# A change to a kernel

A Trainium2 kernel in Tile. Each change is traced through the code before it is run; then its result is given, and at the end why.

## The inputs

From the reference program:

~~~python
D_MODEL = 1024
BATCH = 1
SEQ = 512
DEPTH = 1
DEC_BATCH = 8
DEC_SEQ = 4
PAST_LEN = 4096
PAGE_SIZE = 128
D_CONV = D_MODEL
CONV_K = 31
D_RNN = 5 * D_MODEL // 4
RNN_HEADS = 16
RNN_HEAD_DIM = D_RNN // RNN_HEADS
RNN_CONV_K = 4
RG_C = 8.0
D_FF = 4 * D_MODEL
D_PLE = 256
LN_EPS = 1e-5
DN_ALPHA = (2.0 * DEPTH) ** 0.25
DN_BETA = (8.0 * DEPTH) ** -0.25
OFF_A_VAL = 0
OFF_A_GATE = OFF_A_VAL + D_CONV
OFF_B_X = OFF_A_GATE + D_CONV
OFF_B_GATE = OFF_B_X + D_RNN
OFF_G_A = OFF_B_GATE + D_RNN
OFF_G_B = OFF_G_A + D_MODEL
D_IN = OFF_G_B + D_MODEL
kernel_name = 'conformer_rglru_hybrid_step'
~~~

The reference program's inputs, by name, type and shape:

~~~text
x_prompt: float32 [1, 512, 1024]
x_sample: float32 [8, 4, 1024]
state_conv_a: float32 [1, 8, 30, 1024]
state_conv_b: float32 [1, 8, 3, 1280]
state_h: float32 [1, 8, 1280]
p_prompt: float32 [1, 1, 512, 256]
p_sample: float32 [1, 8, 4, 256]
w_in: float32 [1, 1024, 6656]
w_dw_a: float32 [1, 31, 1024]
b_dw_a: float32 [1, 1024]
ln_a_g: float32 [1, 1024]
ln_a_b: float32 [1, 1024]
w_proj_a: float32 [1, 1024, 1024]
w_dw_b: float32 [1, 4, 1280]
b_dw_b: float32 [1, 1280]
w_rg_a: float32 [1, 16, 80, 80]
b_rg_a: float32 [1, 16, 80]
w_rg_x: float32 [1, 16, 80, 80]
b_rg_x: float32 [1, 16, 80]
rg_lam: float32 [1, 1280]
w_proj_b: float32 [1, 1280, 1024]
w_out: float32 [1, 1024, 1024]
ln1_g: float32 [1, 1024]
ln1_b: float32 [1, 1024]
w_ff1: float32 [1, 1024, 4096]
w_ff2: float32 [1, 4096, 1024]
w_ple_gate: float32 [1, 1024, 1024]
w_ple_proj: float32 [1, 256, 1024]
ln2_g: float32 [1, 1024]
ln2_b: float32 [1, 1024]
~~~

## The kernel

This version passes the check below.

~~~python
import heapq
from contextlib import ExitStack
import concourse.bass as bass
import concourse.tile as tile
from concourse import mybir
from concourse.masks import make_identity
from concourse._compat import with_exitstack
F32 = mybir.dt.float32
F32R = mybir.dt.float32r
AF = mybir.ActivationFunctionType
OP = mybir.AluOpType
AX = mybir.AxisListType
P = 128
SEQ, NB, NS = 512, 8, 4
T = SEQ + NB * NS
D, DR, DFF, DPLE = 1024, 1280, 4096, 256
HEADS, HD = 16, 80
CK, RK = 31, 4
EPS = 1e-5
ALPHA = 2.0 ** 0.25
PB = 256
HALVES = ((256, 288), (0, 256))
SLOTS = 71
RAW_BUFS = 3
SPLIT_BUFS = 4
LOAD_AHEAD = 4
HI_AHEAD = 3
LO_AHEAD = 2
LEAD = 0.5
CONV_FIRST = 8.0
CONV_STEP = 13.0
LNA = 57
HB_AT = (36.0, 48.0)
HB_STEP = (0.8, 0.8)
class Timed:
    def __init__(self, eng):
        self.eng, self.t = eng, 0.0
    def __getattr__(self, name):
        fn = getattr(self.eng, name)
        def call(out, *args, **kw):
            n = 1
            for d in (args[0] if name == "tensor_reduce" else out).shape[1:]:
                n *= d
            rate = {"reciprocal": 6.4, "tensor_copy": 0.55, "tensor_scalar": 0.6, "memset": 0.3}.get(name, 1.04)
            self.t += (0.02 if name == "memset" else 0.09) + n * rate / 1000.0
            return fn(out, *args, **kw)
        return call
@with_exitstack
def tile_hybrid_step(ctx: ExitStack, tc: tile.TileContext, I, O):
    nc = tc.nc
    ctx.enter_context(tc.manual_schedule())
    cpool = ctx.enter_context(tc.tile_pool(name="const", bufs=1))
    apool = ctx.enter_context(tc.tile_pool(name="act", bufs=SLOTS))
    wpool = ctx.enter_context(tc.tile_pool(name="wts", bufs=1))
    ppool = ctx.enter_context(tc.tile_pool(name="psum", bufs=1, space=bass.MemoryType.PSUM))
    def act(name, dt=F32):
        return apool.tile([P, T], dt, tag="act", name=name)
    def mm_psum(name):
        return ppool.tile([P, 1024], F32, tag="mm", name=name, bufs=3)
    def misc_psum(name):
        return ppool.tile([P, 512], F32, tag="misc", name=name, bufs=2)
    def tok(ps):
        return ps[:, PB:PB + T]
    def tokh(ps, h):
        o, n = HALVES[h]
        return ps[:, PB + o:PB + o + n]
    def cols(t, h):
        o, n = HALVES[h]
        return t[:, o:o + n]
    V, S, G = Timed(nc.vector), nc.scalar, nc.gpsimd
    pe = {"t": 0.0}
    ident = cpool.tile([P, P], F32, name="ident")
    make_identity(nc, ident)
    ones = cpool.tile([P, P], F32R, name="ones")
    eps_t = cpool.tile([P, 1], F32, name="eps_t")
    G.memset(eps_t, EPS)
    ones_f = cpool.tile([P, P], F32, name="ones_f")
    G.memset(ones_f, 1.0 / D)
    S.activation(ones, ones_f, AF.Copy)
    specs = []
    def w_spec(w, row0, nk, col0, ncol):
        src = w[row0:row0 + nk * P, col0:col0 + ncol].rearrange("(k p) m -> p k m", p=P)
        def load(raw):
            nc.sync.dma_start(raw[:, :nk * ncol].rearrange("p (k m) -> p k m", k=nk), src)
        specs.append((load, nk * ncol))
    KT_M0 = (0, 0, 1, 2, 3)
    KT_N = (2, 3, 3, 3, 2)
    KT_BASE = (0, 256, 640, 0, 384)
    def rg_spec(w, g, part):
        kts = (0, 1, 2) if part == 0 else (3, 4)
        used = sum(KT_N[k] for k in kts) * P
        def load(raw):
            G.memset(raw[:, :used], 0.0)
            for hh in range(8):
                lo_r, hi_r = hh * HD, hh * HD + HD
                for kt in kts:
                    a, b = max(lo_r, kt * P), min(hi_r, kt * P + P)
                    if a >= b:
                        continue
                    c0 = KT_BASE[kt] + hh * HD - KT_M0[kt] * P
                    nc.sync.dma_start(raw[a - kt * P:b - kt * P, c0:c0 + HD],
                                      w[g * 8 + hh, a - lo_r:b - lo_r, :])
        specs.append((load, used))
    raws, his, splits = {}, {}, {}
    state = {"next": 0, "loaded": 0, "hi": 0, "lo": 0, "done": 0}
    def load_raw():
        j = state["loaded"]
        raws[j] = wpool.tile([P, 1024], F32, tag="raw", name=f"raw{j}", bufs=RAW_BUFS)
        specs[j][0](raws[j])
        state["loaded"] += 1
    def split_hi():
        j = state["hi"]
        n = specs[j][1]
        his[j] = wpool.tile([P, 1024], F32R, tag="hi", name=f"hi{j}", bufs=SPLIT_BUFS)
        S.activation(his[j][:, :n], raws[j][:, :n], AF.Copy)
        state["hi"] += 1
    def split_lo():
        j = state["lo"]
        n = specs[j][1]
        lo = wpool.tile([P, 1024], F32R, tag="lo", name=f"lo{j}", bufs=SPLIT_BUFS)
        hi, raw = his.pop(j), raws.pop(j)
        V.tensor_sub(lo[:, :n], raw[:, :n], hi[:, :n].bitcast(F32))
        splits[j] = (hi, lo)
        state["lo"] += 1
    def advance(i):
        n = len(specs)
        while state["loaded"] < min(n, i + LOAD_AHEAD + 1):
            load_raw()
        while state["hi"] < min(n, i + HI_AHEAD + 1, state["done"] + SPLIT_BUFS):
            split_hi()
        while state["lo"] < min(state["hi"], i + LO_AHEAD + 1):
            split_lo()
    def next_chunk():
        i = state["next"]
        state["next"] += 1
        need(i)
        if i:
            advance(i)
        return splits.pop(i)
    def done(n=1):
        state["done"] += n
        advance(state["next"] - 1)
    beside = []
    count = [0]
    def put(deadline, ready, fn):
        heapq.heappush(beside, (deadline, count[0], pe["t"] + ready, fn))
        count[0] += 1
    def chain(deadline, ready, *lists):
        for k in range(max(len(q) for q in lists)):
            for q in lists:
                if k < len(q):
                    put(deadline, ready, q[k])
    def pop(ok):
        for i, it in enumerate(sorted(beside)):
            if ok(it):
                beside.remove(it)
                heapq.heapify(beside)
                it[3]()
                return True
        return False
    def need(chunk):
        while pop(lambda it: it[0] <= chunk):
            pass
    def fill(lead=None):
        while V.t < pe["t"] + (LEAD if lead is None else lead):
            if not pop(lambda it: it[2] <= pe["t"]):
                V.t = pe["t"]
                return
    def mm(ps, w, c0, a, start, stop, halves=(0, 1)):
        passes = ((w[0], a[0]), (w[0], a[1]), (w[1], a[0]))
        for pi, (ww, aa) in enumerate(passes):
            for h in halves:
                nc.tensor.matmul(tokh(ps, h), ww[:, c0:c0 + P], cols(aa, h),
                                 start=start and pi == 0, stop=stop and pi == 2)
                pe["t"] += HALVES[h][1] / 2400.0
    def plan(w, rows, col0, npair):
        for p in range(npair):
            for r in range(0, rows, 4 * P):
                w_spec(w, r, min(4, (rows - r) // P), col0 + 256 * p, 256)
    def pair(acts, mt0, evac, between=None, nkt=None):
        nkt = nkt or len(acts)
        pss = [mm_psum(f"ps{state['next']}_{j}") for j in range(2)]
        for k0 in range(0, nkt, 4):
            w = next_chunk()
            nk = min(4, nkt - k0)
            for j in range(2):
                for k in range(nk):
                    mm(pss[j], w, k * 256 + j * P, acts[k0 + k], k0 + k == 0, k0 + k == nkt - 1)
                if between is not None and k0 == 0 and j == 0:
                    between()
                fill()
                if k0 + nk == nkt:
                    evac(mt0 + j, pss[j], None)
            state["done"] += 1
    def quad_halves(acts, mt0, evac, between=None):
        nkt = len(acts)
        chunks = []
        nch = nkt // 4
        for h in range(2):
            for j in range(4):
                if h == 0 and j % 2 == 0:
                    for _ in range(nch):
                        chunks.append(next_chunk())
                ps = mm_psum(f"psq{state['next']}_{h}_{j}")
                for k in range(nkt):
                    mm(ps, chunks[(j // 2) * nch + k // 4], (k % 4) * 256 + (j % 2) * P, acts[k],
                       k == 0, k == nkt - 1, halves=(h,))
                fill()
                evac(mt0 + j, ps, h)
                if h == 1 and j % 2:
                    done(nch)
                if between is not None:
                    between(h, j)
    def split_act(src, name, hi_eng=None, lo_eng=None):
        hi, lo = act(name + "h", F32R), act(name + "l", F32R)
        S.activation(hi, src, AF.Copy)
        (lo_eng or V).tensor_sub(lo, src, hi.bitcast(F32))
        return hi, lo
    w_in = I["w_in"][0]
    for p in range(4):
        plan(w_in, D, 1024 + 256 * p, 1)
        plan(w_in, D, 256 * p, 1)
    plan(w_in, D, 2048, 3)
    plan(w_in, D, 3328, 3)
    def plan_rg(g):
        for w in ("w_rg_x", "w_rg_a"):
            for part in range(2):
                rg_spec(I[w][0], g, part)
    RG_AT = [len(specs)]
    plan_rg(0)
    plan(w_in, D, 2048 + 768, 2)
    plan(w_in, D, 3328 + 768, 2)
    RG_AT.append(len(specs))
    plan_rg(1)
    plan(w_in, D, 5632, 4)
    plan(I["w_proj_b"][0], DR, 0, 4)
    plan(w_in, D, 4608, 4)
    plan(I["w_proj_a"][0], D, 0, 4)
    OUT_AT = len(specs)
    plan(I["w_out"][0], D, 0, 4)
    for j in range(2):
        w_spec(I["w_ple_proj"][0], 0, 2, 512 * j, 512)
    plan(I["w_ple_gate"][0], D, 0, 4)
    ff_order = [(1, 0), (1, 1), (2, 0), (1, 2), (2, 1), (1, 3), (2, 2), (2, 3)]
    for kind, q in ff_order:
        if kind == 1:
            plan(I["w_ff1"][0], D, 1024 * q, 4)
        else:
            for p in range(4):
                for r in range(2):
                    w_spec(I["w_ff2"][0], 1024 * q + 512 * r, 4, 256 * p, 256)
    xp = I["x_prompt"][0]
    xs = I["x_sample"].rearrange("b t d -> (b t) d")
    xst = {}
    def load_x(half):
        for t in range(5):
            s = act(f"xst{t}_{half}")
            src = xp[P * t:P * t + P] if t < 4 else xs
            nr = P if t < 4 else NB * NS
            nc.sync.dma_start(s[:nr, :512], src[:, 512 * half:512 * half + 512])
            xst[t, half] = s
    def transpose_in(srcs, name):
        ps = mm_psum(name)
        for t, (s, nr) in enumerate(srcs):
            nc.tensor.transpose(ps[:, PB + P * t:PB + P * t + nr], s, ident[:nr, :nr])
        return ps
    x = []
    def transpose_x(cts):
        for ct in cts:
            o = P * (ct % 4)
            ps = transpose_in([(xst[t, ct // 4][:(P if t < 4 else 32), o:o + P], P if t < 4 else 32)
                               for t in range(5)], f"xt{ct}")
            x.append(split_act(tok(ps), f"x{ct}"))
    load_x(0)
    load_raw()
    load_x(1)
    load_raw()
    load_raw()
    transpose_x(range(4))
    split_hi()
    split_lo()
    transpose_x(range(4, 6))
    names_a = ("b_dw_a", "ln_a_g", "ln_a_b", "ln1_g", "ln1_b", "ln2_g", "ln2_b")
    NA = CK + len(names_a)
    par_a = cpool.tile([P, 8, NA], F32, name="par_a")
    ctx_a = [apool.tile([P, 2, NB, CK - 1 + NS], F32, tag="act", name=f"ctx_a{j}") for j in range(4)]
    NR_ = RK + 4 + NB + NB * (RK - 1)
    par_r = cpool.tile([P, 10, NR_], F32, name="par_r")
    ctx_b = cpool.tile([P, 10, NB, RK - 1 + NS], F32, name="ctx_b")
    c2 = cpool.tile([P, 10], F32, name="c2")
    nc4 = cpool.tile([P, 10], F32, name="nc4")
    ag = cpool.tile([P, 8], F32, name="ag")
    ab = cpool.tile([P, 8], F32, name="ab")
    hl = cpool.tile([P, 10, 32], F32, name="hl")
    def A(name, ct):
        j = CK + names_a.index(name)
        return par_a[:, ct, j:j + 1]
    R_OFF = {"b_dw_b": RK, "b_rg_a": RK + 1, "b_rg_x": RK + 2, "rg_lam": RK + 3}
    def R(name, ct):
        j = R_OFF[name]
        return par_r[:, ct, j:j + 1]
    stage = {}
    def load_params():
        ra = [act(f"ra{j}") for j in range(2)]
        for j in range(2):
            c = slice(512 * j, 512 * j + 512)
            nc.sync.dma_start(ra[j][:CK, :512], I["w_dw_a"][0][:, c])
            for i, nm in enumerate(names_a):
                nc.sync.dma_start(ra[j][CK + i:CK + i + 1, :512], I[nm][:, c])
        rr = [act(f"rr{j}") for j in range(3)]
        for j in range(3):
            w = min(512, DR - 512 * j)
            c = slice(512 * j, 512 * j + w)
            nc.sync.dma_start(rr[j][:RK, :w], I["w_dw_b"][0][:, c])
            for nm, r in R_OFF.items():
                src = I[nm].rearrange("o h d -> o (h d)") if nm.startswith("b_rg") else I[nm]
                nc.sync.dma_start(rr[j][r:r + 1, :w], src[:, c])
            nc.sync.dma_start(rr[j][RK + 4:RK + 12, :w], I["state_h"][0][:, c])
            nc.sync.dma_start(rr[j][RK + 12:NR_, :w], I["state_conv_b"][0].rearrange("b r d -> (b r) d")[:, c])
        sa_rows = I["state_conv_a"][0].rearrange("b r d -> (b r) d")
        for q in range(2):
            for j in range(2):
                s = act(f"sst{q}_{j}")
                nc.sync.dma_start(s[:120, :512], sa_rows[120 * q:120 * q + 120, 512 * j:512 * j + 512])
                stage[q, j] = s
        stage["ra"], stage["rr"] = ra, rr
    def transpose_params():
        ra, rr = stage["ra"], stage["rr"]
        ps = misc_psum("ppa")
        for ct in range(8):
            nc.tensor.transpose(ps[:, NA * ct:NA * ct + NA], ra[ct // 4][:NA, P * (ct % 4):P * (ct % 4) + P],
                                ident[:NA, :NA])
        V.tensor_copy(par_a.rearrange("p a b -> p (a b)"), ps[:, :8 * NA])
        ps = misc_psum("ppr")
        for ct in range(10):
            nc.tensor.transpose(ps[:, NR_ * ct:NR_ * ct + NR_], rr[ct // 4][:NR_, P * (ct % 4):P * (ct % 4) + P],
                                ident[:NR_, :NR_])
        V.tensor_copy(par_r.rearrange("p a b -> p (a b)"), ps[:, :10 * NR_])
        G.tensor_copy(ctx_b[:, :, :, 0:RK - 1],
                      par_r[:, :, RK + 12:NR_].rearrange("p c (b r) -> p c b r", r=RK - 1))
    def transpose_states():
        for q in range(2):
            for j in range(2):
                ps = misc_psum(f"pst{q}{j}")
                for c in range(4):
                    nc.tensor.transpose(ps[:, 120 * c:120 * c + 120], stage[q, j][:120, P * c:P * c + P],
                                        ident[:120, :120])
                for c in range(2):
                    S.activation(ctx_a[2 * j + c][:, :, 4 * q:4 * q + 4, 0:CK - 1],
                                 ps[:, 240 * c:240 * c + 240].rearrange("p (c b r) -> p c b r", c=2, r=CK - 1),
                                 AF.Copy)
    def param_math():
        lam = par_r[:, :, RK + 3]
        def small(n):
            return cpool.tile([P, 10], F32, name=n)
        nl, al, e, d, z, z2, s = (small(n) for n in ("nl", "al", "e", "d", "z", "z2", "s"))
        V.tensor_scalar(nl, lam, -1.0, None, op0=OP.mult)
        V.tensor_max(al, lam, nl)
        S.activation(e, al, AF.Exp, scale=-1.0)
        V.tensor_scalar(d, e, 2.0, None, op0=OP.add)
        V.reciprocal(d, d)
        V.tensor_mul(z, e, d)
        V.tensor_mul(z2, z, z)
        V.tensor_scalar(s, z2, 1.0 / 19.0, 1.0 / 17.0, op0=OP.mult, op1=OP.add)
        for k in (15, 13, 11, 9, 7, 5, 3, 1):
            V.tensor_mul(s, s, z2)
            V.tensor_scalar(s, s, 1.0 / k, None, op0=OP.add)
        V.tensor_mul(s, s, z)
        V.tensor_scalar(nl, nl, 0.0, None, op0=OP.max)
        V.scalar_tensor_tensor(s, s, 2.0, nl, op0=OP.mult, op1=OP.add)
        V.tensor_scalar(c2, s, 4.0, None, op0=OP.mult)
        V.tensor_scalar(nc4, s, -8.0, None, op0=OP.mult)
        V.tensor_scalar(ag, par_a[:, :, CK + 3], ALPHA, None, op0=OP.mult)
        V.tensor_scalar(ab, par_a[:, :, CK + 4], ALPHA, None, op0=OP.mult)
    class Norm:
        def __init__(self, name, tiles, total):
            self.n, self.t, self.total = name, tiles, total
            self.mu, self.rs = {}, {}
            self.v = None
            self.s2 = None
            self.sq = {}
        def mean_prep(self, h):
            if self.s2 is None:
                self.s2 = (act(self.n + "sh", F32R), act(self.n + "sl", F32R))
            S.activation(cols(self.s2[0], h), cols(self.total, h), AF.Copy)
            V.tensor_sub(cols(self.s2[1], h), cols(self.total, h), cols(self.s2[0], h).bitcast(F32))
        def _mm(self, pair_, h, nm):
            ps = misc_psum(self.n + nm + str(h))
            o, n = HALVES[h]
            for i in range(2):
                nc.tensor.matmul(ps[:, :n], ones, cols(pair_[i], h), start=i == 0, stop=i == 1)
            return ps[:, :n]
        def mean_mm(self, h):
            self.mu[h] = self._mm(self.s2, h, "mu")
        def center(self, h, ct):
            if self.v is None:
                self.v = act(self.n + "v")
            d = cols(self.t[ct], h)
            V.tensor_sub(d, d, self.mu[h])
            if ct == 0:
                S.activation(cols(self.v, h), d, AF.Square)
            else:
                if (ct, "sq") not in self.sq:
                    self.sq[ct, "sq"] = act(f"{self.n}sq{ct}")
                S.activation(cols(self.sq[ct, "sq"], h), d, AF.Square)
        def add_sq(self, h, ct):
            if ct:
                V.tensor_add(cols(self.v, h), cols(self.v, h), cols(self.sq[ct, "sq"], h))
        def var_prep(self, h):
            S.activation(cols(self.s2[0], h), cols(self.v, h), AF.Copy)
            V.tensor_sub(cols(self.s2[1], h), cols(self.v, h), cols(self.s2[0], h).bitcast(F32))
        def var_mm(self, h):
            ps = self._mm(self.s2, h, "va")
            S.activation(cols(self.v, h), ps, AF.Sqrt, bias=eps_t)
            V.reciprocal(cols(self.v, h), cols(self.v, h))
        def norm(self, h, ct, eng=None):
            d = cols(self.t[ct], h)
            (eng or V).tensor_mul(d, d, cols(self.v, h))
    sg, u, ca = [None] * 8, [None] * 8, [None] * 8
    sum_a = [None]
    out_a = {}
    todo = []
    def evac_gate_a(mt, ps, h):
        sg[mt] = act(f"sg{mt}")
        S.activation(sg[mt], tok(ps), AF.Sigmoid)
    def evac_val_a(mt, ps, h):
        u[mt] = act(f"u{mt}")
        V.tensor_mul(u[mt], tok(ps), sg[mt])
        sg[mt] = None
        for c in range(2):
            V.transpose(st_u[:, c, mt, :], u[mt][:, SEQ - 32 + 32 * c:SEQ + 32 * c])
        G.tensor_copy(ctx_a[mt // 2][:, mt % 2, :, CK - 1:], u[mt][:, SEQ:].rearrange("p (b t) -> p b t", t=NS))
        todo.append(lambda: queue_conv_a(mt))
        if mt > 1:
            while todo:
                todo.pop(0)()
    conv_steps = []
    def queue_conv_a(ct):
        def wk(k):
            return par_a[:, ct, k:k + 1]
        prod = {}
        def products():
            for t in range(NS):
                if t % 2 == 0:
                    prod[t // 2] = apool.tile([P, NB, 2, CK], F32, tag="act", name=f"prod{ct}_{t}")
                G.tensor_mul(prod[t // 2][:, :, t % 2, :], ctx_a[ct // 2][:, ct % 2, :, t:t + CK],
                             par_a[:, ct, 0:CK].unsqueeze(1).to_broadcast([P, NB, CK]))
        def reduce(t):
            cv = conv_s[:, ct, :].rearrange("p (b t) -> p b t", t=NS)
            V.tensor_reduce(cv[:, :, 2 * t:2 * t + 2], prod[t], op=OP.add, axis=AX.X)
        def first():
            ca[ct] = act(f"ca{ct}")
            S.activation(ca[ct][:, :SEQ], u[ct][:, :SEQ], AF.Identity, scale=wk(CK - 1), bias=A("b_dw_a", ct))
            S.activation(ca[ct][:, SEQ:], conv_s[:, ct, :], AF.Identity, bias=A("b_dw_a", ct))
        def tap(k):
            s = CK - 1 - k
            V.scalar_tensor_tensor(ca[ct][:, s:SEQ], u[ct][:, :SEQ - s], wk(k), ca[ct][:, s:SEQ],
                                   op0=OP.mult, op1=OP.add)
        def last():
            if ct == 0:
                sum_a[0] = act("sum_a")
                V.tensor_copy(sum_a[0], ca[ct])
            else:
                G.tensor_add(sum_a[0], sum_a[0], ca[ct])
        t = CONV_FIRST + CONV_STEP * (ct // 2)
        products()
        chain(6 + 2.2 * ct, 4.0, [lambda t=t: reduce(t) for t in range(2)])
        conv_steps.append((first, [lambda k=k: tap(k) for k in range(CK - 1)] + [last]))
        if ct % 2:
            for f, _ in conv_steps[-2:]:
                put(t, 9.0, f)
            chain(t, 12.0, conv_steps[-2][1], conv_steps[-1][1])
    conv_s = cpool.tile([P, 8, NB * NS], F32, name="conv_s")
    st_u = apool.tile([P, 2, 8, 32], F32, tag="act", name="st_u")
    def blocks(w, q, nt):
        return w.rearrange("r (c k i) -> r c k i", k=4, i=32)[:, :, q, :]
    def state_a():
        for q in range(4):
            put(21 + q, 6.0 * q, lambda q=q: store_a(q))
    def store_a(q):
            nc.sync.dma_start(blocks(O[2][0, 0], q, 8), st_u[32 * q + 2:32 * q + 32, 0])
            nc.sync.dma_start(O[5][0, :, CK - 1 - NS:, :].rearrange("b t (c k i) -> b t c k i", k=4, i=32)[:, :, :, q],
                              st_u[32 * q:32 * q + 32, 1])
    def start_rest():
        transpose_x(range(6, 8))
        advance(0)
    load_params()
    for p in range(4):
        pair(x, 2 * p, evac_gate_a, between=start_rest if p == 0 else None, nkt=8)
        pair(x, 2 * p, evac_val_a)
        if p == 0:
            transpose_params()
            param_math()
            transpose_states()
            while todo:
                todo.pop(0)()
    def state_ctx():
        nc.sync.dma_start(O[5][0, :, 0:CK - 1 - NS, :], I["state_conv_a"][0, :, NS:CK - 1, :])
    put(20, 8.0, state_a)
    put(30, 40.0, state_ctx)
    bx, cb, cbs, gate, hb = [None] * 10, [None] * 10, [None] * 10, [None] * 10, [None] * 10
    stb = {}
    conv_b_steps, conv_b_due = [], []
    def evac_bx(mt, ps, h):
        bx[mt] = act(f"bx{mt}")
        S.activation(bx[mt], tok(ps), AF.Copy)
        G.tensor_copy(ctx_b[:, mt, :, RK - 1:], bx[mt][:, SEQ:].rearrange("p (b t) -> p b t", t=NS))
        G.tensor_copy(tb[:, mt, 0:3], bx[mt][:, SEQ - 3:SEQ])
        G.tensor_copy(tb[:, mt, 3:27].rearrange("p (b t) -> p b t", t=3),
                      bx[mt][:, SEQ:].rearrange("p (b t) -> p b t", t=NS)[:, :, 1:])
        conv_b(mt, 0)
        dl = RG_AT[mt // 5] - (4 if mt % 5 < 3 else 2) - (2 if mt < 5 else 0)
        conv_b_steps.append([lambda k=k: conv_tap_b(mt, k) for k in range(RK - 1)]
                            + [lambda: conv_b(mt, 2), lambda: put(dl + 2, 1.5, lambda: split_cb(mt))])
        if mt % 2:
            chain(min(dl, conv_b_due[-1]), 2.5, conv_b_steps[-2], conv_b_steps[-1])
        conv_b_due.append(dl)
    def split_cb(ct):
        hi = act(f"cb{ct}h", F32R)
        S.activation(hi, cb[ct], AF.Copy)
        def rest():
            lo = act(f"cb{ct}l", F32R)
            V.tensor_sub(lo, cb[ct], hi.bitcast(F32))
            cbs[ct] = (hi, lo)
        put(RG_AT[ct // 5] - 1, 1.0, rest)
    def conv_tap_b(ct, k):
        s = RK - 1 - k
        V.scalar_tensor_tensor(cb[ct][:, s:SEQ], bx[ct][:, :SEQ - s], par_r[:, ct, k:k + 1], cb[ct][:, s:SEQ],
                               op0=OP.mult, op1=OP.add)
    def conv_b(ct, step):
        def wk(k):
            return par_r[:, ct, k:k + 1]
        if step == 0:
            cb[ct] = act(f"cb{ct}")
            S.activation(cb[ct][:, :SEQ], bx[ct][:, :SEQ], AF.Identity, scale=wk(RK - 1), bias=R("b_dw_b", ct))
        elif step == 2:
            c = cb[ct][:, SEQ:].rearrange("p (b t) -> p b t", t=NS)
            V.tensor_scalar(c, ctx_b[:, ct, :, 0:NS], wk(0), R("b_dw_b", ct), op0=OP.mult, op1=OP.add)
            for k in range(1, RK):
                V.scalar_tensor_tensor(c, ctx_b[:, ct, :, k:k + NS], wk(k), c, op0=OP.mult, op1=OP.add)
    tb = apool.tile([P, 10, 32], F32, tag="act", name="tb")
    st_b = apool.tile([P, 10, 32], F32, tag="act", name="st_b")
    G.memset(tb, 0.0)
    G.memset(hl, 0.0)
    def state_b():
        V.transpose(st_b.rearrange("p a b -> p (a b)"), tb.rearrange("p a b -> p (a b)"))
        put(99, 6.0, store_b)
    def store_b():
        rows = O[6][0].rearrange("b r d -> (b r) d")
        for q in range(4):
            nc.sync.dma_start(blocks(O[3][0, 0], q, 10), st_b[32 * q:32 * q + 3])
            nc.sync.dma_start(blocks(rows, q, 10), st_b[32 * q + 3:32 * q + 27])
    for p in range(3):
        pair(x, 2 * p, evac_bx)
    def evac_bgate(mt, ps, h):
        gate[mt] = act(f"gate{mt}")
        S.activation(gate[mt], tok(ps), AF.Gelu_apprx_tanh)
    for p in range(3):
        pair(x, 2 * p, evac_bgate)
    th, sq, aa, gg = ([None] * 10 for _ in range(4))
    def rg_group(g):
        b0 = 5 * g
        def prod(mt, w, isx):
            ps = mm_psum(f"rg{g}_{mt}_{isx}")
            kts = [k for k in range(5) if KT_M0[k] <= mt < KT_M0[k] + KT_N[k]]
            for k in kts:
                c0 = KT_BASE[k] + (mt - KT_M0[k]) * P
                mm(ps, w[0 if k < 3 else 1], c0, cbs[b0 + k], k == kts[0], k == kts[-1])
            ct = b0 + mt
            if not isx:
                th[ct] = act(f"th{ct}")
                S.activation(th[ct], tok(ps), AF.Sigmoid, bias=R("b_rg_a", ct))
            else:
                gg[ct] = act(f"gg{ct}")
                S.activation(gg[ct], tok(ps), AF.Sigmoid, bias=R("b_rg_x", ct))
                G.tensor_mul(gg[ct], gg[ct], cb[ct])
            fill()
        def decay_act(mt):
            ct = b0 + mt
            aa[ct] = act(f"aa{ct}")
            S.activation(aa[ct], th[ct], AF.Exp, scale=nc4[:, ct:ct + 1])
            S.activation(th[ct], th[ct], AF.Tanh, scale=c2[:, ct:ct + 1])
        def roots(mt):
            ct = b0 + mt
            sq[ct] = act(f"sq{ct}")
            S.activation(sq[ct], th[ct], AF.Sqrt)
        def finish(ct, dl):
            hi = act(f"hb{ct}h", F32R)
            S.activation(hi, gate[ct], AF.Copy)
            def rest():
                lo = act(f"hb{ct}l", F32R)
                V.tensor_sub(lo, gate[ct], hi.bitcast(F32))
                hb[ct] = (hi, lo)
            put(dl, 1.0, rest)
        def scan(mt, dl):
            ct = b0 + mt
            t8 = cpool.tile([P, NB], F32, tag="t8", name=f"t8_{ct}", bufs=2)
            a0 = aa[ct][:, SEQ::NS]
            def last():
                V.tensor_tensor_scan(sq[ct], aa[ct], gg[ct], 0.0, op0=OP.mult, op1=OP.add)
                G.tensor_copy(hl[:, ct, 0:9], sq[ct][:, SEQ - 1::NS])
                G.tensor_mul(gate[ct], gate[ct], sq[ct])
                put(dl, 3.0, lambda: finish(ct, dl))
            return [
                lambda: V.scalar_tensor_tensor(aa[ct], aa[ct], 1.0, th[ct], op0=OP.add, op1=OP.mult),
                lambda: V.scalar_tensor_tensor(sq[ct], aa[ct], -2.0, sq[ct], op0=OP.add, op1=OP.mult),
                lambda: V.memset(sq[ct][:, 0:1], -1.0),
                lambda: V.tensor_scalar(aa[ct], aa[ct], -1.0, 1.0, op0=OP.mult, op1=OP.add),
                lambda: V.scalar_tensor_tensor(gg[ct], gg[ct], -1.0, sq[ct], op0=OP.mult, op1=OP.mult),
                lambda: V.tensor_mul(t8, a0, par_r[:, ct, RK + 4:RK + 12]),
                lambda: V.tensor_add(gg[ct][:, SEQ::NS], gg[ct][:, SEQ::NS], t8),
                lambda: V.memset(a0, 0.0),
                last]
        for isx in (1, 0):
            w = [next_chunk(), next_chunk()]
            for mt in range(5):
                prod(mt, w, isx)
                if mt > 2:
                    done()
        for mt in range(5):
            decay_act(mt)
        for mt in range(5):
            roots(mt)
        for mts in ((0, 1), (2, 3), (4,)):
            dl = HB_AT[g] + mts[0] * HB_STEP[g]
            chain(dl, 11.0 + 0.5 * mts[0], *[scan(mt, dl) for mt in mts])
    rg_group(0)
    for p in range(3, 5):
        pair(x, 2 * p, evac_bx)
    put(36, 6.0, state_b)
    for p in range(3, 5):
        pair(x, 2 * p, evac_bgate)
    rg_group(1)
    lna = Norm("lna", ca, None)
    cas = [None] * 8
    def lna_center():
        lna.total = None
        seq = [(h, ct) for ct in range(8) for h in range(2)]
        for i, (h, ct) in enumerate(seq):
            put(LNA + 1 + 0.3 * i, 1.5, lambda h=h, ct=ct: lna.center(h, ct))
            if i:
                put(LNA + 1.2 + 0.3 * i, 1.5, lambda h=seq[i - 1][0], ct=seq[i - 1][1]: lna.add_sq(h, ct))
        put(LNA + 6, 1.5, lambda: lna.add_sq(1, 7))
    def lna_out(ct):
        V.tensor_mul(ca[ct], ca[ct], lna.v)
        y, s = act(f"lay{ct}"), act(f"las{ct}")
        S.activation(y, ca[ct], AF.Identity, scale=A("ln_a_g", ct), bias=A("ln_a_b", ct))
        S.activation(s, y, AF.Sigmoid)
        G.tensor_mul(y, y, s)
        def hi_part():
            hi = act(f"cas{ct}h", F32R)
            S.activation(hi, y, AF.Copy)
            def rest():
                lo = act(f"cas{ct}l", F32R)
                V.tensor_sub(lo, y, hi.bitcast(F32))
                cas[ct] = (hi, lo)
            put(LNA + 14.9, 1.5, rest)
        put(LNA + 14.5, 3.5, hi_part)
    sb = [None] * 8
    def evac_gb(mt, ps, h):
        sb[mt] = act(f"sb{mt}")
        S.activation(sb[mt], tok(ps), AF.Sigmoid)
    for p in range(4):
        pair(x, 2 * p, evac_gb)
    def evac_projb(mt, ps, h):
        V.tensor_mul(sb[mt], tok(ps), sb[mt])
    def state_h():
        st_h = apool.tile([P, 10, 32], F32, tag="act", name="st_h")
        V.transpose(st_h.rearrange("p a b -> p (a b)"), hl.rearrange("p a b -> p (a b)"))
        def store():
            for q in range(4):
                nc.sync.dma_start(blocks(O[4][0], q, 10), st_h[32 * q:32 * q + 1])
                nc.sync.dma_start(blocks(O[7][0], q, 10), st_h[32 * q + 1:32 * q + 9])
        put(99, 5.0, store)
    put(60, 10.0, state_h)
    for p in range(4):
        pair(hb, 2 * p, evac_projb, nkt=10)
        if p == 1:
            need(LNA)
            lna.total = sum_a[0]
            for h in range(2):
                lna.mean_prep(h)
        if p == 2:
            for h in range(2):
                lna.mean_mm(h)
            lna_center()
    hb = None
    sa = [None] * 8
    def evac_ga(mt, ps, h):
        sa[mt] = act(f"sa{mt}")
        S.activation(sa[mt], tok(ps), AF.Sigmoid)
    pair(x, 0, evac_ga)
    need(LNA + 8)
    for h in range(2):
        lna.var_prep(h)
    pair(x, 2, evac_ga)
    for h in range(2):
        lna.var_mm(h)
    for ct in range(8):
        put(LNA + 10 + 0.6 * ct, 5.0, lambda ct=ct: lna_out(ct))
    for p in range(2, 4):
        pair(x, 2 * p, evac_ga)
    mix = [None] * 8
    def evac_proja(mt, ps, h):
        V.tensor_mul(sa[mt], tok(ps), sa[mt])
        G.tensor_add(sa[mt], sa[mt], sb[mt])
        def hi_part():
            hi = act(f"mix{mt}h", F32R)
            S.activation(hi, sa[mt], AF.Copy)
            def rest():
                lo = act(f"mix{mt}l", F32R)
                V.tensor_sub(lo, sa[mt], hi.bitcast(F32))
                mix[mt] = (hi, lo)
            put(OUT_AT + mt // 4 - 0.5, 0.6, rest)
        put(OUT_AT + mt // 4 - 0.7, 1.5, hi_part)
    for p in range(4):
        pair(cas, 2 * p, evac_proja)
    cas = ca = None
    res = [None] * 8
    sum1 = act("sum1")
    def evac_out(mt, ps, h):
        hs = (0, 1) if h is None else (h,)
        if res[mt] is None:
            res[mt] = act(f"res{mt}")
        for hh in hs if h is not None else (None,):
            r = res[mt] if hh is None else cols(res[mt], hh)
            pp_ = tok(ps) if hh is None else tokh(ps, hh)
            xh = x[mt][0] if hh is None else cols(x[mt][0], hh)
            xl = x[mt][1] if hh is None else cols(x[mt][1], hh)
            st = sum1 if hh is None else cols(sum1, hh)
            V.scalar_tensor_tensor(r, xh.bitcast(F32), ALPHA, pp_, op0=OP.mult, op1=OP.add)
            V.scalar_tensor_tensor(r, xl.bitcast(F32), ALPHA, r, op0=OP.mult, op1=OP.add)
            if mt == 0:
                G.tensor_copy(st, r)
            else:
                V.tensor_add(st, st, r)
    pst, pin = [], []
    ppr = I["p_prompt"][0, 0]
    psm = I["p_sample"][0].rearrange("b t d -> (b t) d")
    for t in range(5):
        s = act(f"pst{t}")
        nr = P if t < 4 else 32
        nc.sync.dma_start(s[:nr, :DPLE], ppr[P * t:P * t + P] if t < 4 else psm)
        pst.append(s)
    pair(mix, 0, evac_out, nkt=8)
    pair(mix, 2, evac_out)
    for ct in range(2):
        ps = transpose_in([(pst[t][:(P if t < 4 else 32), P * ct:P * ct + P], P if t < 4 else 32)
                           for t in range(5)], f"pt{ct}")
        pin.append(split_act(tok(ps), f"p{ct}"))
    ln1 = Norm("ln1", res, sum1)
    x1 = [(act(f"x1h{c}", F32R), act(f"x1l{c}", F32R)) for c in range(8)]
    def center(n, h, cts):
        for ct in cts:
            n.center(h, ct)
            if ct:
                n.add_sq(h, ct - 1)
        if cts[-1] == 7:
            n.add_sq(h, 7)
    def between1(h, j):
        if h == 0 and j == 3:
            ln1.mean_prep(0)
        if h == 1 and j == 0:
            ln1.mean_mm(0)
            center(ln1, 0, range(0, 3))
        if h == 1 and j == 1:
            center(ln1, 0, range(3, 6))
        if h == 1 and j == 2:
            center(ln1, 0, range(6, 8))
            ln1.var_prep(0)
    quad_halves(mix, 4, evac_out, between1)
    ln1.var_mm(0)
    ln1.mean_prep(1)
    def finish1(h):
        def lo(ct):
            V.tensor_sub(cols(x1[ct][1], h), cols(res[ct], h), cols(x1[ct][0], h).bitcast(F32))
        for ct in range(8):
            ln1.norm(h, ct)
            r = cols(res[ct], h)
            S.activation(r, r, AF.Identity, scale=A("ln1_g", ct), bias=A("ln1_b", ct))
            S.activation(cols(x1[ct][0], h), r, AF.Copy)
            if ct > 1:
                lo(ct - 2)
        lo(6)
        lo(7)
    pp = [None] * 8
    for j in range(2):
        w = next_chunk()
        for c in range(4):
            ps = mm_psum(f"pps{j}_{c}")
            for k in range(2):
                mm(ps, w, k * 512 + c * P, pin[k], k == 0, k == 1)
            if j == 0 and c == 0:
                finish1(0)
                ln1.mean_mm(1)
            if j == 0 and c == 2:
                center(ln1, 1, range(8))
                ln1.var_prep(1)
            pp[4 * j + c] = act(f"pp{4 * j + c}")
            S.activation(pp[4 * j + c], tok(ps), AF.Copy)
        done()
    acc = [act(f"acc{c}") for c in range(8)]
    def evac_ple(mt, ps, h):
        sel = (lambda q: q) if h is None else (lambda q: cols(q, h))
        a = sel(acc[mt])
        S.activation(a, tok(ps) if h is None else tokh(ps, h), AF.Sigmoid)
        V.tensor_mul(a, a, sel(pp[mt]))
        for part in x1[mt]:
            V.scalar_tensor_tensor(a, sel(part).bitcast(F32), ALPHA, a, op0=OP.mult, op1=OP.add)
    def between2(h, j):
        if h == 0 and j == 0:
            ln1.var_mm(1)
            finish1(1)
    quad_halves(x1, 0, evac_ple, between2)
    for p in range(2, 4):
        pair(x1, 2 * p, evac_ple)
    res = pp = None
    hid = {}
    def evac_ff1(q):
        hid[q] = [None] * 8
        def f(mt, ps, h):
            t = act(f"ff{q}_{mt}")
            S.activation(t, tok(ps), AF.Relu)
            S.activation(t, t, AF.Square)
            hid[q][mt] = split_act(t, f"hid{q}_{mt}")
        return f
    def evac_ff2(mt, ps, h):
        a = acc[mt] if h is None else cols(acc[mt], h)
        V.tensor_add(a, a, tok(ps) if h is None else tokh(ps, h))
    yp = O[0][0]
    ys = O[1].rearrange("b t d -> (b t) d")
    rows = {}
    stats = {}
    def turn(ps, t, cts, c0):
        nr = P if t < 4 else 32
        for ct in cts:
            nc.tensor.transpose(ps[:nr, c0 + P * (ct % 4):c0 + P * (ct % 4) + P],
                                acc[ct][:, P * t:P * t + nr], ident)
        return ps[:nr, c0:c0 + 512]
    def row_stats(t, j, ps):
        nr = P if t < 4 else 32
        if t not in stats:
            stats[t] = (cpool.tile([P, 2, 6], F32, tag="bn", name=f"bn{t}", bufs=3),
                        cpool.tile([P, 2], F32, tag="mv", name=f"mv{t}", bufs=3))
        V.bn_stats(stats[t][0][:nr, j, :], ps)
    def row_scale(t):
        nr = P if t < 4 else 32
        bn, mv = stats[t]
        V.bn_aggr(mv[:nr], bn[:nr])
        S.activation(mv[:nr, 1:2], mv[:nr, 1:2], AF.Sqrt, bias=eps_t[:nr])
        V.reciprocal(mv[:nr, 1:2], mv[:nr, 1:2])
    def row_out(t, j, ps):
        nr = P if t < 4 else 32
        mv = stats[t][1]
        c = slice(512 * j, 512 * j + 512)
        y = act(f"y{t}_{j}")[:nr, :512]
        V.scalar_tensor_tensor(y, ps, mv[:nr, 0:1], rows["g"][:nr, c], op0=OP.subtract, op1=OP.mult)
        V.scalar_tensor_tensor(y, y, mv[:nr, 1:2], rows["b"][:nr, c], op0=OP.mult, op1=OP.add)
        nc.sync.dma_start((yp[P * t:P * t + P] if t < 4 else ys)[:, c], y)
    def tile_out(t):
        ps = mm_psum(f"yo{t}")
        parts = [turn(ps, t, range(4 * j, 4 * j + 4), 512 * j) for j in range(2)]
        for j in range(2):
            row_stats(t, j, parts[j])
        row_scale(t)
        for j in range(2):
            row_out(t, j, parts[j])
    early = {}
    def between3(h, j):
        if h == 0 and j == 0:
            for nm in ("g", "b"):
                rows[nm] = wpool.tile([P, D], F32, tag="raw", name=f"rows_{nm}", bufs=RAW_BUFS)
                nc.sync.dma_start(rows[nm], I["ln2_" + nm].to_broadcast([P, D]))
        if h == 0 and j == 2:
            for t in (0, 1):
                early[t] = turn(misc_psum(f"ye{t}"), t, range(4), 0)
        if h == 1 and j < 3:
            tile_out((4, 2, 3)[j])
    for kind, q in ff_order:
        if kind == 1:
            e = evac_ff1(q)
            for p in range(4):
                pair(x1, 2 * p, e)
        elif q < 3:
            for p in range(4):
                pair(hid[q], 2 * p, evac_ff2)
            hid[q] = None
        else:
            for p in range(2):
                pair(hid[q], 2 * p, evac_ff2)
            quad_halves(hid[q], 4, evac_ff2, between3)
    for t in (0, 1):
        row_stats(t, 0, early[t])
    ps = mm_psum("yo01")
    late = [turn(ps, t, range(4, 8), 512 * t) for t in (0, 1)]
    for t in (0, 1):
        row_stats(t, 1, late[t])
        row_scale(t)
    for t in (0, 1):
        row_out(t, 0, early[t])
        row_out(t, 1, late[t])
_INS = ["x_prompt", "x_sample", "state_conv_a", "state_conv_b", "state_h", "p_prompt", "p_sample",
        "w_in", "w_dw_a", "b_dw_a", "ln_a_g", "ln_a_b", "w_proj_a", "w_dw_b", "b_dw_b", "w_rg_a", "b_rg_a",
        "w_rg_x", "b_rg_x", "rg_lam", "w_proj_b", "w_out", "ln1_g", "ln1_b", "w_ff1", "w_ff2",
        "w_ple_gate", "w_ple_proj", "ln2_g", "ln2_b"]
_OUTS = [(1, 512, 1024), (8, 4, 1024), (1, 1, 30, 1024), (1, 1, 3, 1280), (1, 1, 1280),
         (1, 8, 30, 1024), (1, 8, 3, 1280), (1, 8, 1280)]
def kernel(**inputs):
    import numpy as _np
    import concourse.bacc as _bacc
    from concourse.bass_utils import run_bass_kernel_spmd as _run
    nc = _bacc.Bacc("TRN2", target_bir_lowering=False, num_devices=1)
    arrays, ins = {}, {}
    for name in _INS:
        a = _np.ascontiguousarray(inputs[name])
        arrays[f"in_{name}_dram"] = a
        ins[name] = nc.dram_tensor(f"in_{name}_dram", a.shape, F32, kind="ExternalInput").ap()
    outs = [nc.dram_tensor(f"out_{i}_dram", s, F32, kind="ExternalOutput").ap() for i, s in enumerate(_OUTS)]
    with tile.TileContext(nc) as tc:
        tile_hybrid_step(tc, ins, outs)
    r = _run(nc, [arrays], core_ids=[0])
    return tuple(r.results[0][f"out_{i}_dram"] for i in range(len(_OUTS)))
~~~

## The check

Each version is built for the chip and then run in the instruction-level simulator with its race detector on. The run must end, and the outputs must be finite and agree with the reference within bounds. A version can fail by a data race, a semaphore race, a deadlock, NaN or inf, wrong values, a read of memory that it has not written, or a refusal by the build. The simulator fills memory that was never written with NaN and refuses most reads of bytes that still belong to an earlier tile. Tile gives a tile its slot at its first write; tiles of one tag take their slots in the order in which the code first writes them, while other ready work may be reordered; a deadlock over slots is found when the kernel is built.

## Change 1, to the kernel above

~~~diff
--- before.py
+++ after.py
@@ -1,4 +1,4 @@
-import heapq
+import bisect
 from contextlib import ExitStack
 import concourse.bass as bass
 import concourse.tile as tile
@@ -142,24 +142,23 @@
         advance(state["next"] - 1)
     beside = []
     count = [0]
-    def put(deadline, ready, fn):
-        heapq.heappush(beside, (deadline, count[0], pe["t"] + ready, fn))
+    def put(order, ready, fn, due=None):
+        bisect.insort(beside, (order, count[0], pe["t"] + ready, order if due is None else due, fn))
         count[0] += 1
-    def chain(deadline, ready, *lists):
+    def chain(order, ready, *lists, due=None):
         for k in range(max(len(q) for q in lists)):
             for q in lists:
                 if k < len(q):
-                    put(deadline, ready, q[k])
+                    put(order, ready, q[k], due)
     def pop(ok):
-        for i, it in enumerate(sorted(beside)):
+        for i, it in enumerate(beside):
             if ok(it):
-                beside.remove(it)
-                heapq.heapify(beside)
-                it[3]()
+                del beside[i]
+                it[4]()
                 return True
         return False
     def need(chunk):
-        while pop(lambda it: it[0] <= chunk):
+        while pop(lambda it: it[3] <= chunk):
             pass
     def fill(lead=None):
         while V.t < pe["t"] + (LEAD if lead is None else lead):
@@ -233,6 +232,7 @@
     RG_AT.append(len(specs))
     plan_rg(1)
     plan(w_in, D, 5632, 4)
+    PROJ_B = len(specs)
     plan(I["w_proj_b"][0], DR, 0, 4)
     plan(w_in, D, 4608, 4)
     plan(I["w_proj_a"][0], D, 0, 4)
@@ -468,8 +468,8 @@
         conv_steps.append((first, [lambda k=k: tap(k) for k in range(CK - 1)] + [last]))
         if ct % 2:
             for f, _ in conv_steps[-2:]:
-                put(t, 9.0, f)
-            chain(t, 12.0, conv_steps[-2][1], conv_steps[-1][1])
+                put(t, 9.0, f, LNA)
+            chain(t, 12.0, conv_steps[-2][1], conv_steps[-1][1], due=LNA)
     conv_s = cpool.tile([P, 8, NB * NS], F32, name="conv_s")
     st_u = apool.tile([P, 2, 8, 32], F32, tag="act", name="st_u")
     def blocks(w, q, nt):
@@ -584,15 +584,15 @@
             ct = b0 + mt
             sq[ct] = act(f"sq{ct}")
             S.activation(sq[ct], th[ct], AF.Sqrt)
-        def finish(ct, dl):
+        def finish(ct, dl, due):
             hi = act(f"hb{ct}h", F32R)
             S.activation(hi, gate[ct], AF.Copy)
             def rest():
                 lo = act(f"hb{ct}l", F32R)
                 V.tensor_sub(lo, gate[ct], hi.bitcast(F32))
                 hb[ct] = (hi, lo)
-            put(dl, 1.0, rest)
-        def scan(mt, dl):
+            put(dl, 1.0, rest, due)
+        def scan(mt, dl, due):
             ct = b0 + mt
             t8 = cpool.tile([P, NB], F32, tag="t8", name=f"t8_{ct}", bufs=2)
             a0 = aa[ct][:, SEQ::NS]
@@ -600,7 +600,7 @@
                 V.tensor_tensor_scan(sq[ct], aa[ct], gg[ct], 0.0, op0=OP.mult, op1=OP.add)
                 G.tensor_copy(hl[:, ct, 0:9], sq[ct][:, SEQ - 1::NS])
                 G.tensor_mul(gate[ct], gate[ct], sq[ct])
-                put(dl, 3.0, lambda: finish(ct, dl))
+                put(dl, 3.0, lambda: finish(ct, dl, due), due)
             return [
                 lambda: V.scalar_tensor_tensor(aa[ct], aa[ct], 1.0, th[ct], op0=OP.add, op1=OP.mult),
                 lambda: V.scalar_tensor_tensor(sq[ct], aa[ct], -2.0, sq[ct], op0=OP.add, op1=OP.mult),
@@ -623,7 +623,8 @@
             roots(mt)
         for mts in ((0, 1), (2, 3), (4,)):
             dl = HB_AT[g] + mts[0] * HB_STEP[g]
-            chain(dl, 11.0 + 0.5 * mts[0], *[scan(mt, dl) for mt in mts])
+            due = PROJ_B + (1 if g else -4)
+            chain(dl, 11.0 + 0.5 * mts[0], *[scan(mt, dl, due) for mt in mts], due=due)
     rg_group(0)
     for p in range(3, 5):
         pair(x, 2 * p, evac_bx)
~~~

### Trace

1. Diff, hunk by hunk.
   - `heapq` becomes `bisect`. Queue items are now `(order, count, ready, due, fn)`, `pop` runs `it[4]()`, and `need` tests `it[3]`.
   - `PROJ_B = len(specs)` is recorded before the proj_b plan.
   - Conv `first`/`tap`/`last` keep orders 8, 21, 34, 47 but get due `LNA` = 57. Tiles: `u`, `ca`, `sum_a` of tag "act".
   - `scan`/`finish`/`rest` of the RG groups keep `HB_AT` orders but get due `PROJ_B - 4` (g=0) or `PROJ_B + 1` (g=1). Tiles: `th`, `sq`, `aa`, `gg`, `gate`, `hb`, all of tag "act", and `t8`.
   - No instruction, PSUM bank or operand changes. Only emission order moves.

2. Queue mechanics. `count` is unique, so a tuple comparison never reaches `due` or `fn`. `pop` deletes index i before running the callback and returns immediately, so insertions by the callback do not disturb the loop. With `due=None`, `due` equals `order`, which is the old rule. Closed.

3. Chunk numbers. Val/gate A take 16 chunks, bx 16–21, bgate 22–27, RG group 0 28–31, bx 32–35, bgate 36–39, RG group 1 40–43, gb 44–51. So `PROJ_B` = 52, group 0 is due at 48 and group 1 at 53. proj_b occupies 52–63.

4. Is `hb` filled before use? `pair(hb, 0)` reads acts 0–3 in chunk 52 and acts 4–7 in chunk 53. `next_chunk` runs `need(i)` before the matmuls, and `need` loops until nothing due remains, including nested `finish` and `rest`, which carry the same due. Group 0 (ct 0–4) is complete at 48, and group 1 (ct 5–9) by `need(53)`. Closed.

5. Does `lna` read `ca` too early? `need(LNA)` runs before `mean_prep`, and chunk 57 itself forces due 57. Could `first` read `conv_s` before `reduce`? For ct 2–7 the reduces have orders 10.4–21.4, below their `first` orders 21, 34, 47. For ct 1 (8.2 against 8) the emission up to chunk 8 is unchanged by the diff, because no removed forcing occurs earlier. `state_h` (order 60, ready +10) becomes ready only after chunk 53's need. Closed.

6. Slots of tag "act": 71. Question: what stays live when forcing is delayed? Conv costs the same either way: a ct holds `u` before its `first`, `u` and `ca` during, and `ca` after. For eight cts that is 8, plus 2 for a pair in progress, plus `sum_a`.
   A group 0 ct differs. Before its scan it holds `th`, `sq`, `aa`, `gg` and `gate`, five slots. Afterwards it holds two (`hb` hi and lo). Unscanned, group 0 holds 25 instead of 10. The old orders 36, 37.6, 39.2 forced all of that by chunk 40; now only `fill` can do so before 48.

7. Does `fill` reach the scans before chunk 40? `fill` pops the lowest ready order, and conv orders 8, 21, 34 (ct 0–5) come before 36. Count the kernel's own clocks.
   - PE: a full chunk is 24 products × 544/2400 = 5.44 us. Chunk 6 starts at 32.64. Chunk 28 starts at 152.3; group 0 takes 26 products × 0.227 × 3 = 17.7 us, ending at 170.0; eight more chunks bring chunk 40 to 213.5.
   - V: at pe 32.64 the reduces of ct 0 and 1 are popped, the taps are not ready (33.76), and `V.t` is set to 32.64. From there ready taps always exist, so `V.t` tracks pe to about +1.
   - Budget: about 182 us to chunk 40.
   - Forced V work in that span: lo splits 8–42, about 39.2 us; six `u` evacuations with transposes, 5.4; twelve reduces, 7.3; ten bx columns at 3.0 each (three taps, the small steps, the lo split), 30; ct 0's `last` and `state_b`, 0.8. Sum about 82.7, leaving about 99 us.
   - Taps: per ct, 30 ops over 14895 elements × 1.04 ns plus 30 × 0.09 = 18.2 us. Six cts need 109 us.
   So conv pair (4, 5) is still unfinished at chunk 40, and no group 0 scan step has been popped.

8. Correction check: could the forced work be overstated by enough to finish two cts' scans? Ten more microseconds are needed for the taps, then 6.6 us for an interleaved pair of scans. Group 1 itself lasts 17.7 us with about 4 us of lo splits, so scans (0, 1) end only around or after the group's products. The margin exceeds the rounding in step 7.

9. Count live slots at the opening of group 1:
   - `x` hi/lo: 16, read later by gb, ga and out.
   - `ca` 0–5: 6; `u` 4, 5 in progress: 2; `u` 6, 7: 2; `sum_a`: 1. Total 11.
   - `st_b`: 1, since `store_b` has order 99 behind the backlog.
   - Group 0: 25.
   - Group 1: `gate` 5, `cb` 5, `cbs` hi/lo 10. Total 20.
   Sum 73 against 71, before the first `gg` of group 1 adds one and the `th` tiles follow. With group 0 at 10 here, as in the old order, the sum would be 58.

10. Is it only a wait? The next releases are `u` 4/5, after the remaining taps on V, then the group 0 scans. Those V instructions are emitted after the blocked writes. `split_cb` for ct 8, 9 is due at 40, and its `rest` writes `cbs` lo on V: if that write lacks a slot, V stops ahead of the very taps that would release one. If S blocks on a `gate` or `hi` write instead, the later `split_hi` of chunk 43 sits behind it on S. The V `split_lo` of chunk 43, emitted at group 1's second `next_chunk`, waits on that, again ahead of most of the taps. The kernel runs under `tc.manual_schedule()`, so each engine issues its instructions in the order written and neither steps past. The cycle closes.

11. Other places: `t8` has two slots; each chain uses at most two at once and orders do not mix groups. PSUM use is unchanged. Both close.

12. Forecast: values and ordering hold, but delaying group 0's scans to 48 leaves 25 slots held while group 1 opens, beyond 71, with the releasing instructions behind the blocked ones. The build should report a slot deadlock. The remaining doubt is the time estimate of step 7.

Verdict before the run: it deadlocks (chance of passing: 13 in 100).

### Result

The version deadlocked.

~~~text
DeadlockException: Deadlock detected!
Tile raw45_3155 (needed by I-3156, InstDMACopy from kernel.py::84) is waiting for a slot of tag 'raw' of pool 'wts' (bufs=3); all of that tag's slots are held by raw42_3007, raw43_3074, raw44_3149.
Tile cb9h_3145 (needed by I-3146, InstActivation from kernel.py::520) is waiting for a slot of tag 'act' of pool 'act' (bufs=71); all of that tag's slots are held by aa0_2532, aa1_2535, aa2_2538, aa3_2541, aa4_2544, ca0_713, ca1_716, ca2_1508, ca3_1511, ca4_2457, ca5_2460, cb5_1835, cb5h_2987, cb5l_3068, cb6_2663, cb6h_3003, cb6l_3070, cb7_2698, cb7h_3005, cb7l_3072, cb8_2801, cb8h_3141, cb8l_3143, cb9_2836, gate0_1957, gate1_1983, gate2_2105, gate3_2134, gate4_2255, gate5_2284, gate6_2952, gate7_2983, gate8_3109, gate9_3139, gg0_2309, gg1_2331, gg2_2355, gg3_2380, gg4_2402, sq0_2547, sq1_2549 [cut]
Tile rg1_3_1_3222 (needed by I-3223, InstMatmult from kernel.py::172) is waiting for a slot of tag 'mm' of pool 'psum' (bufs=3); all of that tag's slots are held by rg1_0_1_3159, rg1_1_1_3175, rg1_2_1_3197.
If the tiles on a line above must be live at the same time, raise bufs= for their tag or give some of them another tag.
  line 920, in kernel: with tile.TileContext(nc) as tc:
~~~

## Trying a fix

Steps 6 to 10 found it: cb9h_3145 lacks one of 71 act slots while aa0–aa4 and gg0–gg4 stay held (list cut after sq1). Group 0 needs a due before RG_AT[1]; group 1's 53 likewise leaves 71 counted when sb7 opens, so both dues move.

~~~diff
--- before.py
+++ after.py
@@ -624,5 +624,5 @@
         for mts in ((0, 1), (2, 3), (4,)):
             dl = HB_AT[g] + mts[0] * HB_STEP[g]
-            due = PROJ_B + (1 if g else -4)
+            due = (PROJ_B if g else RG_AT[1]) - 2
             chain(dl, 11.0 + 0.5 * mts[0], *[scan(mt, dl, due) for mt in mts], due=due)
     rg_group(0)
~~~

Group 0 is forced at 38, so it holds 10 slots when group 1 opens: 58 by step 9's count. Group 1 is forced at 50, with six sb tiles: 16 + 11 + 1 + 10 + 25 + 6 = 69. The convolution keeps its late due, and hb is complete before 52. The remaining risk is a missed live tile, with only two slots to spare at 50; the count favours a pass. Chance of passing: 86 in 100.

The patched version passed the check.

The run confirms that the patched version builds and agrees with the reference; it was not run on a chip. The patch cures the fault. The reported wait comes before group 1's scans are queued, so it is group 0's due that lifts it. Of the change's delay of the scans the patch keeps two chunks for the first two columns of each group (38 for 36, 50 for 48). The next two columns are forced at the same chunk as before the change (38 and 50), and the last one earlier (38 for 40, 50 for 52). What stays of the change is mainly the late due of the convolution. "likewise" is too strong: 71 counted tiles fit 71 slots, and no run tested group 1's due alone. That group 0 needs a due before `RG_AT[1]` is also too strong: with a due of 40, `need(40)` would still pop the scans, whose orders end at 39.2, ahead of `split_cb` for ct 8 and 9 at order 40. No run tested that either.

## Why change 1 failed

The rule that decides the case comes from the message and the code: in this kernel's schedule a write without a slot of its tag holds up the later instructions of its engine, so the work that frees slots must not stand behind that write, on its engine or on one that waits for it.

Before the change the scan orders 36, 37.6 and 39.2 were also deadlines. `need` therefore emitted group 0's scans by chunk 40, before the last forced splits of group 1, whatever convolution work was still queued.

On a chip. The build stops while the instructions are being ordered, so no program exists and nothing reaches a chip.

The trace in hindsight. The forecast was right. Steps 6 to 10 decided it.

Step 9's sum of 73 includes the hi and lo parts of ct 9; without those two it is exactly 71, which fits the message, whose list is cut. Steps 7 and 8 rested on the kernel's own time estimates, and the message confirms their consequence. Step 10 left open which write blocks first: it is the ScalarE write of the hi part, and the VectorE stop follows from it. The listed `raw` and `mm` waits are consequences. The patched version forces the scans at 38, ahead of that write, and passed.

To carry over. When a change delays the forced emission of work that frees slots, count the live tiles of the tag at each later forced group of writes, and check whether the freeing instructions are emitted behind a write that cannot get a slot, on its engine or on one that waits for it.
